# A change to a kernel

A Trainium2 kernel in raw Bass. Each change is traced through the code before it is run; then its result is given, and at the end why.

## The inputs

From the reference program:

~~~python
D_MODEL = 1024
BATCH = 1
SEQ = 512
DEPTH = 1
MEM_LEN = 256
CONV_WIDTH = D_MODEL // 2
CONV_K = 3
ATT_HEADS = 8
HEAD_DIM = 64
ATT_WIDTH = ATT_HEADS * HEAD_DIM
KV_GROUPS = 2
Q_PER_KV = ATT_HEADS // KV_GROUPS
KV_WIDTH = KV_GROUPS * HEAD_DIM
MIX_WIDTH = CONV_WIDTH + ATT_WIDTH
CMP_BLOCK = 32
CMP_STRIDE = 16
CMP_HIDDEN = 256
SLC_BLOCK = 64
N_SELECT = 16
WINDOW = 512
Q_BLOCK = 128
ROPE_THETA = 10000.0
X_HEADS = 4
X_HEAD_DIM = D_MODEL // X_HEADS
D_FF = -(-8 * D_MODEL // (3 * 256)) * 256
EPS = 1e-6
FORCE = 1e4
W_IN_COLS = 3 * CONV_WIDTH + ATT_WIDTH + 6 * KV_WIDTH + 3 * ATT_HEADS
GRID_W = 64
MEM_TOKENS = 256
MLSTM_HEADS = 4
MLSTM_QK_DIM = 64
MLSTM_V_DIM = 128
MLSTM_CHUNK = 64
MLSTM_CONV = 5
NA_HEADS = 8
NA_HEAD_DIM = 32
NA_WIN_ROWS = 8
NA_WIN_COLS = 16
MEM_HEADS = 4
MEM_HEAD_DIM = 64
N_BRANCH = 3
D_FF_2 = 4 * D_MODEL
MLSTM_QK_W = MLSTM_HEADS * MLSTM_QK_DIM
MLSTM_V_W = MLSTM_HEADS * MLSTM_V_DIM
NA_W = NA_HEADS * NA_HEAD_DIM
def setup_inputs(seed=0):
    out = dict(first_inputs(seed))
    for name, value in second_inputs(seed + 1).items():
        if name != "x":
            out[name + "_2"] = value
    return out
def setup_inputs(seed=0):
    import zlib
    import numpy as np
    out = dict(_drawn_inputs(seed))
    spreads = {}
    factors = {'pe_kc': 4.69,
     'conv_b_2': 8.0,
     'b_igate_2': 40.398,
     'g_mlstm_2': 3.849,
     'g_na_q_2': 8.0,
     'g_na_k_2': 8.0,
     'rpb_2': 48.682,
     'g_mem_2': 8.0,
     'g_mem_q_2': 8.0,
     'g_mem_k_2': 8.0}
    for name, (base, spread) in spreads.items():
        noise = np.random.default_rng([zlib.crc32(name.encode()), seed]).standard_normal(out[name].shape)
        drawn = base * np.exp(spread * noise) if base else spread * noise
        out[name] = __import__('jax').numpy.asarray(drawn.astype(out[name].dtype))
    for name, factor in factors.items():
        out[name] = (out[name] * factor).astype(out[name].dtype)
    return out
~~~

## The kernel

This version passes the check below. Parts that the changes do not touch are left out, as marked.

~~~python
from contextlib import ExitStack
import numpy as np
import concourse.bass as bass
from concourse import mybir
F32 = mybir.dt.float32
F32R = mybir.dt.float32r
I32 = mybir.dt.int32
ALU = mybir.AluOpType
ACT = mybir.ActivationFunctionType
X = mybir.AxisListType.X
P = 128
D, S, MEM = 1024, 512, 256
KT, ST, MT = D // P, S // P, MEM // P
EPS = 1e-6
HD = 64
# ... lines 16 to 27 left out
LOW = 512
# ... lines 29 to 33 left out
LH, LQ, LV = 4, 64, 128
MH, MD = 4, 64
HALVES = (slice(0, 64), slice(64, P))
QUARTERS = tuple(slice(32 * i, 32 * i + 32) for i in range(4))
ATT_ORDER = (0, 3, 1, 2)
# ... lines 39 to 54 left out
class Chunk:
    def __init__(self, group, srcs, kts, cols, split=True):
        self.group, self.srcs, self.kts, self.cols, self.split = group, srcs, kts, cols, split
# ... lines 58 to 62 left out
class Plan:
# ... lines 64 to 72 left out
        bank = self.banks[self.turn % len(self.banks)]
        self.turn += 1
        before = self.bank_owner.get(bank)
# ... lines 76 to 87 left out
    def group(self, name, mode, readers):
        g = self.groups[name] = Group(name, mode, readers)
        return g
    def columns(self, name, w, cols, readers="A", banks=None):
        g = self.group(name, "T", readers)
# ... lines 93 to 99 left out
    def rows(self, name, w, c0, halves, ntok, readers="A", k0=0, kts=8):
        g = self.group(name, "N", readers)
        for half in range(halves):
# ... lines 103 to 105 left out
            for i, part in enumerate(parts):
                r0 = (k0 + part[0]) * P
                src = w[r0:r0 + len(part) * P, c0 + 512 * half:c0 + 512 * half + 512]
# ... lines 109 to 112 left out
def make_plan(a):
# ... lines 114 to 118 left out
    g = p.group("gates", "G", "A")
# ... lines 120 to 122 left out
    for name in ("kc", "vc"):
        g = p.group("cmp_" + name, "C", "A")
# ... lines 125 to 142 left out
    for s, (k0, n) in enumerate(FF_PARTS):
        g = p.group(f"gu{s}", "T", "A")
# ... lines 145 to 157 left out
    g = p.group("if", "I", "A")
# ... lines 159 to 167 left out
    p.columns("gate2", w2, [2576 + b * D + cp * 256 for cp in range(4) for b in range(3)],
              banks={8: (3,), 9: (2,), 10: (0, 1)})
    p.use(0, 1, 2, 3)
    for cp in range(4):
        g = p.group(f"proj2_{cp}", "T", "V")
        cs = slice(cp * 256, cp * 256 + 256)
        c = Chunk(g, [(0, 4, 0, 256, a["w_proj_mlstm_2"][:, cs]), (4, 6, 0, 256, a["w_proj_na_2"][:, cs]),
                      (6, 8, 0, 256, a["w_proj_mem_2"][:, cs])], list(range(8)), 256)
# ... lines 176 to 184 left out
    for c in p.chunks:
        c.home = HOMES.get(c.group.name) if c is c.group.chunks[0] else None
        c.before = None
# ... lines 188 to 199 left out
    def tell(self, ins, sem, n=1):
        self.mark(ins, sem, n)
        self.eng.wait_ge(sem, self.count[sem.name])
# ... lines 203 to 205 left out
    def link(self, ins):
        self.tell(ins, self.chain)
def low_pieces(c):
    return 1 if c.group.mode == "I" else -(-len(c.kts) * c.cols // LOW)
# ... lines 210 to 223 left out
def program(nc, a, out):
# ... lines 225 to 234 left out
    with ExitStack() as ctx:
# ... lines 236 to 239 left out
        h = sb("h", [P, ST, D])
# ... lines 241 to 243 left out
        stage = sb("stage", [P, 2, D])
        qbuf = sb("qbuf", [P, 2, S])
        junk_at = nc.sbuf_base
        junk = sb("junk", [P, D], mybir.dt.bfloat16)
# ... lines 248 to 252 left out
        rms = sb("rms", [P, 64])
# ... lines 254 to 256 left out
        shared = sb("share", [P, 512 + D])
        share, share2 = shared[:, 0:512], shared[:, 512:512 + D]
# ... lines 259 to 278 left out
        kxT, vx = at("kxT", 69696, [P, KT, MEM]), at("vx", 61504, [P, MT, D])
# ... lines 280 to 282 left out
        ynat = at("ynat", 32832, [P, ST, D])
# ... lines 284 to 289 left out
        mem_nat = at("mem_nat", 61504, [P, MT, D])
# ... lines 291 to 313 left out
        gnat = [at("gain_natural", 49216, [P, D]), shared[:, 0:D]]
# ... lines 315 to 327 left out
        mem_nat2 = at("mem_nat2", 61504, [P, MT, D])
# ... lines 329 to 351 left out
        gpost = share2
# ... lines 353 to 355 left out
        bank = [ctx.enter_context(nc.psum_tensor(f"bank{i}", [P, S], F32)) for i in range(8)]
# ... lines 357 to 368 left out
        dense_done, dense_a, dense_v = sem("dense_done"), sem("dense_evac_act"), sem("dense_evac_dve")
        act_chain, dve_chain, pool_chain = sem("act_chain"), sem("dve_chain"), sem("pool_chain")
# ... lines 371 to 378 left out
        rms_done, xn_ready, tr_done = sem("rms_done"), sem("xn_ready"), sem("tr_done")
        q_ready, hi_done, lo_done, h_ready = sem("q_ready"), sem("hi_done"), sem("lo_done"), sem("h_ready")
# ... lines 381 to 418 left out
        gnat_in, y_sq = sem("gain_natural_in"), sem("y_squared")
        y_q, y_hi, y_lo, out_done = sem("y_q"), sem("y_hi"), sem("y_lo"), sem("out_done")
        block = ctx.enter_context(nc.Block())
        def evacuated(eng, n):
            for r, rank in plan.tiles[n][2].items():
                eng.wait_ge({"A": dense_a, "V": dense_v, "H": hid_q, "X": vx_taken, "N": n_in}[r], rank)
# ... lines 425 to 469 left out
        def mem_item(a):
            hd, qt = a // ST, a % ST
            return slice(MD * (hd % 2), MD * (hd % 2) + MD), hd, qt * P
# ... lines 473 to 486 left out
        def _(sp):
# ... lines 488 to 512 left out
            before = {
# ... lines 514 to 516 left out
                "ox": lambda: (post_gain("norm_x_post", h_ready, 4),
                               natural_gain(0, "norm_ffn_pre", xn_ready, ntile["hx", 3] + 1)),
                "down0": lambda: second_memory(),
                "gu2": lambda: (post_gain("norm_ffn_post", h_ready, 8),
# ... lines 521 to 535 left out
            def natural_gain(i, name, dead, count):
                sp.wait_ge(dead, count)
                sp.dma_start(gnat[i][:, :], a[name].rearrange("(o d) -> o d", o=1).broadcast_to([P, D]))\
# ... lines 539 to 542 left out
            def post_gain(name, dead, count):
                sp.wait_ge(dead, count)
                sp.dma_start(gpost[:, :], a[name].rearrange("(o d) -> o d", o=1).broadcast_to([P, D]))\
# ... lines 546 to 577 left out
            for c in plan.chunks:
# ... lines 579 to 581 left out
                if c is c.group.chunks[0] and c.group.name in before:
                    before[c.group.name]()
# ... lines 584 to 586 left out
                if c.group.name == "gate2":
                    i = c.group.chunks.index(c)
# ... lines 589 to 600 left out
                for k0, k1, c0, c1, src in c.srcs:
                    width = c.cols if c.group.mode != "I" else 16
# ... lines 603 to 606 left out
            for half in range(2):
                for j in range(ST):
                    evacuated(sp, G["dn3"].tiles[4 * half + j])
                    cs = slice(512 * half, 512 * half + 512)
                    sp.dma_start(ov[:, j, cs], h[:, j, cs]).then_inc(out_done, 16)
# ... lines 612 to 617 left out
        def split_slot(c, t):
            if t is raw:
                slot = raw[:, c.n % RAW, :]
                if c.group.mode == "I":
                    return slot[:, 0:P].rearrange("p (k q e) -> p k q e", q=4, e=4)
            else:
                slot = t[:, c.turn, :] if c.home is None else homes[c.home][t is wl][:, :]
                if c.group.mode == "I":
# ... lines 626 to 628 left out
        def _(pool):
# ... lines 630 to 648 left out
            def low_parts(upto):
                while done[0] < len(splits) and splits[done[0]].n <= upto:
                    c = splits[done[0]]
                    done[0] += 1
                    if c.group.mode == "I":
# ... lines 654 to 659 left out
                    if c.group.mode == "I":
# ... lines 661 to 663 left out
                    for o in range(0, width, LOW):
                        cs = slice(o, min(o + LOW, width))
                        ins = pool.tensor_tensor(low[:, cs], full[:, cs], high[:, cs], ALU.subtract)
# ... lines 667 to 679 left out
            for s in range(STEPS):
# ... lines 681 to 689 left out
                if ph is not None:
                    qt = ATT_ORDER[ph // 2]
                    pool.wait_ge(o_taken, ph + 1)
                    own.tell(pool.tensor_tensor(yatt[:, qt, :], yatt[:, qt, :], branch(ph), ALU.add), y_added)
            low_parts(G["qk2"].chunks[0].n)
            used(pool, G["if"].chunks[0])
            pool.wait_ge(h_ready, 12)
# ... lines 697 to 745 left out
        STATS = [("x", j) for j in range(4)] + [("mem", j) for j in range(2)] + [("att", j) for j in ATT_ORDER]
        for ph, nx in (("yo", "hx"), ("yx", "hf"), ("yf", "h2")):
            if ph == "yf":
                STATS += [("mem2", j) for j in range(2)]
            STATS += [k for j in range(ST) for k in ((ph, j), (nx, j))]
        STATS += [("h4", j) for j in range(4)]
# ... lines 752 to 767 left out
        def _(act):
            own = Own(act, act_chain)
            done = [0]
            def high(upto):
                while done[0] < len(splits) and splits[done[0]].n <= upto:
# ... lines 773 to 778 left out
                    if c.group.name == "vx" and c.home is not None:
                        act.wait_ge(pv_done, 2 * ST * PER_GROUP)
                    if c.group.name == "gu0" and c.home is not None:
                        act.wait_ge(x_out, 2 * XH)
                    if c.group.name == "up0" and c.home is not None:
                        group_used(act, "proj2_3")
                    if c.group.mode == "I":
                        act.wait_ge(spread_zero, 1)
                    own.tell(act.copy(split_slot(c, wh), split_slot(c, raw)), wh_done)
            def stat(key, src, width):
                i = STATS.index(key)
                if key[0] == "x":
                    act.wait_ge(x_in[key[1]], 16)
                r = rms[:, i:i + 1]
                own.link(act.activation(junk[:, 0:width], src, ACT.Square, accum_out=r))
                own.tell(act.activation(r, r, ACT.Sqrt, bias=eps_col[:, 0:1], scale=1.0 / width), rms_done)
# ... lines 795 to 820 left out
            def evac(group, write, between=None):
                g = G[group]
                for c in g.chunks:
                    high(c.n + 1)
                    for n, first, last, m, ks in c.tiles:
                        if last and "A" in plan.tiles[n][2]:
                            act.wait_ge(dense_done, n + 1)
                            write(g.tiles.index(n), tile_bank(n))
# ... lines 829 to 835 left out
            own.link(act.activation(rms[:, 63:64], eps_col[:, 0:1], ACT.Sqrt))
            stat(("x", 0), h[:, 0, :], D)
            high(0)
            stat(("x", 1), h[:, 1, :], D)
            hi(ntile["x", 0])
            stat(("x", 2), h[:, 2, :], D)
            high(1)
            hi(ntile["x", 1])
            stat(("x", 3), h[:, 3, :], D)
# ... lines 845 to 848 left out
            own.tell(act.activation(angk[:, :, :], ang[:, :, :], ACT.Sin, scale=0.5), rope_sin)
# ... lines 850 to 866 left out
            def pieces_out(ps):
                for c, k, q in ps:
                    if k == q == 0:
                        high(c.n + 1)
                    if q == 7 and c.group.name in copy_out:
                        n = c.tiles[k][0]
                        act.wait_ge(dense_done, n + 1)
                        own.tell(copy_out[c.group.name](c.group.tiles.index(n), tile_bank(n)), dense_a)
# ... lines 875 to 878 left out
            def conv_root():
                own.link(act.activation(rms[:, 63:64], eps_col[:, 0:1], ACT.Sqrt))
                act.wait_ge(conv_ss, 1)
                own.tell(act.activation(small[:, 40:44], bank[3][:, 0:ST], ACT.Sqrt, bias=eps_col[:, 0:1],
                                        scale=1.0 / 512), conv_rms)
                own.link(act.activation(rms[:, 63:64], eps_col[:, 0:1], ACT.Exp))
# ... lines 885 to 889 left out
            for c in range(ST):
# ... lines 891 to 893 left out
                own.tell(act.activation(pc[:, c % 2, :, 0:NCMP], scb[:, :, :], ACT.Exp, scale=HD ** -0.5), c_exp)
                pieces_out(cmp_pieces(c))
            def att_square(i):
                act.wait_ge(y_added, 2 * i + 2)
                k = STATS.index(("att", ATT_ORDER[i]))
                own.link(act.activation(junk[:, 0:S], yatt[:, ATT_ORDER[i], :], ACT.Square, accum_out=rms[:, k:k + 1]))
            for s in range(STEPS):
                if s < len(ITEMS):
# ... lines 902 to 904 left out
                    for g in range(GROUPS):
                        act.wait_ge(s_taken, 2 * s + g + 1)
                        own.tell(act.activation(prob[:, s % 2, g, 0:n], prob[:, s % 2, g, 0:n], ACT.Exp,
                                                bias=small[:, 4 * (s % 2) + g:4 * (s % 2) + g + 1],
                                                scale=-1.0,
# ... lines 910 to 921 left out
                if s == STAT_STEP:
                    act.wait_ge(mem_in, 16)
                    stat(("mem", 0), mem_nat[:, 0, :], D)
                    stat(("mem", 1), mem_nat[:, 1, :], D)
# ... lines 926 to 931 left out
                if s in (20, 21, 29):
                    att_square((20, 21, 29).index(s))
                if s == len(ITEMS):
                    k = STATS.index(("att", ATT_ORDER[0]))
                    own.tell(act.activation(rms[:, k:k + 3], rms[:, k:k + 3], ACT.Sqrt, bias=eps_col[:, 0:1],
                                            scale=1.0 / 512), rms_done, 3)
# ... lines 938 to 942 left out
            def post_halves(group, yname, hname, src_ready, following, later=None):
                g = G[group]
                summed = yname == "yf"
                def square(t, acc):
                    half, j = t // 4, t % 4
                    cs = slice(512 * half, 512 * half + 512)
                    n = g.tiles[t]
                    if summed and half == 0:
                        evacuated(act, n)
                        src = ynat[:, j, cs]
# ... lines 953 to 955 left out
                    own.tell(act.activation(junk[:, 0:512], src, ACT.Square, accum_out=acc), y_sq)
                for c in g.chunks[:2]:
                    high(c.n + 1)
                for j in range(ST):
                    square(j, rms[:, 56 + j:57 + j])
                    own.link(act.activation(rms[:, 56 + j:57 + j], rms[:, 56 + j:57 + j], ACT.Identity,
                                            bias=eps_col[:, 0:1], scale=1.0 / D))
                for c in g.chunks[2:]:
                    high(c.n + 1)
                for j in range(ST):
                    i = STATS.index((yname, j))
                    if j == ST - 1:
                        high(following.n + 1)
                    square(4 + j, rms[:, i:i + 1])
                    own.tell(act.activation(rms[:, i:i + 1], rms[:, i:i + 1], ACT.Sqrt, bias=rms[:, 56 + j:57 + j],
                                            scale=1.0 / D), rms_done)
                    if j:
                        hi(ntile[hname, j - 1])
                    residual_stat(hname, j, src_ready)
                if later:
                    high(later.n)
                hi(ntile[hname, 3])
            def residual_stat(hname, j, src_ready):
                act.wait_ge(h_ready, src_ready + j + 1)
                stat((hname, j), h[:, j, :], D)
# ... lines 981 to 1018 left out
            for s in range(3):
# ... lines 1020 to 1031 left out
                if s == 0:
                    act.wait_ge(mem2_in, 16)
                    stat(("mem2", 0), mem_nat2[:, 0, :], D)
                    stat(("mem2", 1), mem_nat2[:, 1, :], D)
                    evac("down0", lambda t, src: own.tell(
                        act.copy(ynat[:, t % 4, 512 * (t // 4):512 * (t // 4) + 512], src[:, :]), dense_a))
# ... lines 1038 to 1053 left out
            own.link(act.activation(gate_rows[:, 2, :], gate_rows[:, 2, :], ACT.Exp, scale=-1.0))
# ... lines 1055 to 1059 left out
            own.tell(act.activation(gate_rows[:, 5, :], gate_rows[:, 5, :], ACT.Exp, scale=-1.0), gr_em)
# ... lines 1061 to 1074 left out
            def n_root(i):
# ... lines 1076 to 1078 left out
                own.tell(act.activation(r, r, ACT.Sqrt, bias=eps_col[:, 0:1], scale=1.0 / (ND if i < 4 else MD)),
# ... lines 1080 to 1145 left out
            for g in range(NH * ST // 2 + 1):
# ... lines 1147 to 1150 left out
                if g < NH * ST // 2:
                    for s in (2 * g, 2 * g + 1):
                        n, o = item_keys(s), item_keys(s) * (s % 2)
                        act.wait_ge(a_taken, s + 1)
                        own.tell(act.activation(nprob[:, g % 2, o:o + n], nprob[:, g % 2, o:o + n], ACT.Exp,
                                                bias=small[:, s % 4:s % 4 + 1], scale=-1.0,
# ... lines 1157 to 1172 left out
            own.tell(act.activation(small[:, 16:32], small[:, 16:32], ACT.Sqrt, bias=eps_col[:, 0:1],
                                    scale=1.0 / LV), n_norm)
# ... lines 1175 to 1212 left out
            for j in range(ST):
                evacuated(act, G["out2"].tiles[j])
                own.link(act.activation(junk[:, 0:512], h[:, j, 0:512], ACT.Square,
                                        accum_out=rms[:, 56 + j:57 + j]))
                own.link(act.activation(rms[:, 56 + j:57 + j], rms[:, 56 + j:57 + j], ACT.Identity,
                                        bias=eps_col[:, 0:1], scale=1.0 / D))
            for j in range(ST):
                r = rms[:, STATS.index(("h4", j)):STATS.index(("h4", j)) + 1]
# ... lines 1221 to 1224 left out
                own.tell(act.activation(r, r, ACT.Sqrt, bias=rms[:, 56 + j:57 + j], scale=1.0 / D), rms_done)
# ... lines 1226 to 1244 left out
        def _(dve):
            own = Own(dve, dve_chain)
            def xn(phase, j, width):
                i = ntile[phase, j]
                k = STATS.index((phase, j))
                dve.wait_ge(rms_done, k + 1)
                own.link(dve.reciprocal(rms[:, k:k + 1], rms[:, k:k + 1]))
                if i >= 2:
                    dve.wait_ge(tr_done, NT[i - 2][3] + NT[i - 2][2])
                if phase in NATURAL:
                    dve.wait_ge(gnat_in, 16 * (NATURAL.index(phase) + 1))
                    own.tell(dve.scalar_tensor_tensor(out=stage[:, i % 2, :], in0=h[:, j, :], scalar=rms[:, k:k + 1],
                                                      in1=gnat[phase == "h4"][:, :], op0=ALU.mult, op1=ALU.mult),
                             xn_ready)
                    return
                dst = mem_nat[:, j, :] if phase == "mem" else stage[:, i % 2, 0:width]
                own.tell(dve.tensor_scalar(dst, SOURCES[phase][:, j, :], rms[:, k:k + 1], None, ALU.mult), xn_ready)
            def lows(phase, j):
                i = ntile[phase, j]
                for b in range(NT[i][2]):
                    r = NT[i][3] + b
                    dst, n = turned(i, b, 1)
                    top, _ = turned(i, b, 0)
                    dve.wait_ge(hi_done, r + 1)
                    own.tell(dve.tensor_tensor(dst, TB[r % 2][:, 0:n * P].rearrange("p (k t) -> p k t", k=n),
                                               top.bitcast(F32), ALU.subtract), lo_done)
# ... lines 1271 to 1291 left out
            def norm(phase, ntok, width):
                for j in range(ntok):
                    xn(phase, j, width)
# ... lines 1295 to 1297 left out
            def tile_in(name, t):
                n = G[name].tiles[t]
                dve.wait_ge(dense_done, n + 1)
                return tile_bank(n)
            dve.wait_ge(vec_tr, 1)
            own.link(dve.tensor_copy(gcol[:, 0:8], SB[1][:, 0:8]))
            norm("x", ST, D)
# ... lines 1305 to 1312 left out
            own.link(dve.tensor_scalar(angk[:, :, :], ang[:, :, :], float(1 / (2 * np.pi)), MAGIC, ALU.mult, ALU.add))
            own.link(dve.tensor_scalar(angk[:, :, :], angk[:, :, :], -MAGIC, None, ALU.add))
            for part in TWO_PI:
                own.link(dve.scalar_tensor_tensor(out=ang[:, :, :], in0=angk[:, :, :], scalar=-part, in1=ang[:, :, :],
                                                  op0=ALU.mult, op1=ALU.add))
# ... lines 1318 to 1321 left out
            for o in (0, 32):
                own.link(dve.tensor_scalar(cosT[:, :, o:o + 32], angk[:, :, :], -2.0, 1.0, ALU.mult, ALU.add))
# ... lines 1324 to 1332 left out
            def rope_q(j):
# ... lines 1334 to 1339 left out
                def add(tt, x, y):
                    s4 = lambda z: z.rearrange("p (g t) d -> p g t d", g=GROUPS)
                    own.tell(tt(out_v, s4(x), s4(y), ALU.add), rot_ready)
                rotate(add, src, 8, j)
            def rope_k(j):
                evacuated(dve, G["kv"].tiles[j])
                dve.wait_ge(rot_tr, 4 + j - 1)
                for br in range(2):
                    src = kvn[:, j, 256 * br:256 * br + P].rearrange("p (g d) -> p g d", g=GROUPS)
                    dst = qrot[:, j % 2, br * P:br * P + P].rearrange("p (g d) -> p g d", g=GROUPS)
                    def add(tt, x, y, dst=dst, br=br):
                        ins = tt(dst, x, y, ALU.add)
                        own.tell(ins, rot_ready) if br else own.link(ins)
                    rotate(add, src, GROUPS, j)
# ... lines 1354 to 1361 left out
            for i, f in enumerate((fk, fv)):
                src = tile_in("kcvc", i)
                for g in range(GROUPS):
                    ps = slice(HD * g, HD * g + HD)
                    for odd in range(2):
                        s = src[ps, odd:odd + 1]
                        tokens = bass.AP(s.tensor, s.offset, [[s.ap[0][0], HD], [2, CMP // 2], [CSTRIDE, NCMP]])
                        ins = dve.tensor_tensor(f[HD * odd:HD * odd + HD, :, g * NCMP:(g + 1) * NCMP], tokens,
                                                bc(peT[ps, i, odd::2, None], [HD, CMP // 2, NCMP]), ALU.add)
                        own.tell(ins, dense_v) if g == odd == 1 else own.link(ins)
# ... lines 1372 to 1386 left out
            for hh in range(4):
                ps = slice(32 * hh, 32 * hh + 32)
                own.tell(dve.tensor_copy(vbd[ps, :, hh, :], TB[1][ps, 0:P].rearrange("p (g d) -> p g d", g=GROUPS)),
                         cmp_kv_in)
            def kc_add(tt, x, y):
                own.tell(tt(kcr[0:NCMP, :].rearrange("p (g d) -> p g d", g=GROUPS), x, y, ALU.add), kc_rot)
# ... lines 1393 to 1403 left out
            def conv(ct):
                src = tile_in("xin", ct)
                evacuated(dve, G["cg"].tiles[ct])
                own.tell(dve.tensor_tensor(zT[:, ct, 2:S + 2], zT[:, ct, 2:S + 2], src[:, :], ALU.mult), dense_v)
                w = lambda k: gcol[:, COL["conv_w"] + 4 * k + ct:COL["conv_w"] + 4 * k + ct + 1]
                own.link(dve.tensor_scalar(qbuf[:, 0, :], zT[:, ct, 0:S], w(0), None, ALU.mult))
                for k in (1, 2):
                    own.link(dve.scalar_tensor_tensor(out=qbuf[:, 0, :], in0=zT[:, ct, k:S + k], scalar=w(k),
                                                      in1=qbuf[:, 0, :], op0=ALU.mult, op1=ALU.add))
                evacuated(dve, G["bg"].tiles[ct])
                own.tell(dve.tensor_tensor(yconv[:, ct, :], qbuf[:, 0, :], bgT[:, ct, :], ALU.mult), conv_y)
            def conv_inverse():
                dve.wait_ge(conv_rms, 1)
                own.link(dve.reciprocal(small[:, 40:44], small[:, 40:44]))
# ... lines 1418 to 1427 left out
            for c in range(ST):
# ... lines 1429 to 1431 left out
                for g in range(GROUPS):
                    own.link(dve.tensor_tensor(scb[:, 4 * g:4 * g + 4, :],
                                               SB[g][:, 0:4 * NCMP].rearrange("p (h j) -> p h j", h=4),
                                               bc(cmask[:, c, None, :], [P, 4, NCMP]), ALU.add))
                own.link(dve.tensor_reduce(small[:, 16:24], scb[:, :, :], X, ALU.max))
                own.tell(dve.tensor_tensor(scb[:, :, :], scb[:, :, :], bc(small[:, 16:24, None], [P, 8, NCMP]),
                                           ALU.subtract), c_shift)
                dve.wait_ge(c_exp, c + 1)
                own.link(dve.tensor_reduce(small[:, 24:32], pc[:, c % 2, :, 0:NCMP], X, ALU.add))
                own.link(dve.reciprocal(small[:, 24:32], small[:, 24:32]))
                own.link(dve.tensor_tensor(small[:, 32:40], small[:, 24:32], gates[:, c, 0:24:3], ALU.mult))
                if c == 0:
                    own.link(dve.tensor_scalar(small[:, 32:40], small[:, 32:40], small[:, 95:96], None, ALU.mult))
                dve.wait_ge(c_tr, c + 1)
                if c:
                    dve.wait_ge(c_out, c)
                own.tell(dve.tensor_copy(pcT[:, :, :], TB[0][:, 0:2 * P].rearrange("p (g q) -> p g q", g=2)), c_trin)
                dve.wait_ge(c_out, c + 1)
                own.tell(dve.tensor_tensor(yatt[:, c, :].rearrange("p (h d) -> p h d", h=8),
                                           bank[3][:, :].rearrange("p (h d) -> p h d", h=8),
                                           bc(small[:, 32:40, None], [P, 8, HD]), ALU.mult), c_used)
            def branch_out(ph):
                qt, br = ATT_ORDER[ph // 2], ph % 2
                dve.wait_ge(s_exp, 8 * ph + 8)
                den, scale = small[:, 16 + 8 * (ph % 2):24 + 8 * (ph % 2)], small[:, 32:40]
                own.link(dve.reciprocal(scale, den))
                own.link(dve.tensor_tensor(scale, scale, gates[:, qt, 1 + br:24:3], ALU.mult))
                dve.wait_ge(pv_done, 4 * ph + 4)
                if ph >= 2:
                    dve.wait_ge(y_added, ph - 1)
                v = lambda z: z.rearrange("p (h d) -> p h d", h=8)
                return dve.tensor_tensor(v(branch(ph)), v(bank[2 + br][:, :]), bc(scale[:, :, None], [P, 8, HD]), ALU.mult)
            for s in range(STEPS):
                if s < len(ITEMS):
                    qt = ITEMS[s][0]
                    n = (qt + 1) * P
                    if s >= 2:
                        dve.wait_ge(pt_done, 2 * s - 2)
                    dve.wait_ge(s_done, 2 * s + 2)
                    for g in range(GROUPS):
                        o = 4 * (s % 2) + g
                        own.tell(dve.tensor_tensor_reduce(
                            out=prob[:, s % 2, g, 0:n], in0=SB[g][:, 0:n], in1=causal[:, 512 - n:512],
                            scale=-HD ** -0.5, scalar=3e38, op0=ALU.add, op1=ALU.min, accum_out=small[:, o:o + 1]),
                            s_taken)
                if CONV_STEP <= s < CONV_STEP + 4:
                    conv(s - CONV_STEP)
                if SUM_STEP + 2 <= s < SUM_STEP + 4:
                    conv_scaled(2 * (s - SUM_STEP - 2))
                if 1 <= s <= len(ITEMS):
                    i = s - 1
                    k = ITEMS[i][0] + 1
                    dve.wait_ge(pt_done, 2 * i + 2)
                    if i >= 2:
                        dve.wait_ge(pv_done, i - 1)
                    own.tell(dve.tensor_copy(probT[:, i % 2, 1, 0:k, :],
                                             TB[1][:, 0:k * P].rearrange("p (k q) -> p k q", k=k)), pt_v)
                if branch_step(s) is not None:
                    own.tell(branch_out(branch_step(s)), o_taken)
                if s == STAT_STEP + 1:
                    xn("mem", 0, D)
                    xn("mem", 1, D)
                if s == SUM_STEP + 1:
                    conv_inverse()
                if MEM_STEP + 1 <= s < MEM_STEP + 3:
                    ql("mem", s - MEM_STEP - 1)
            first, second, third, last = ATT_ORDER
            xn("att", first, 512)
            own.link(branch_out(2 * ST - 1))
            dve.wait_ge(y_added, 2 * ST - 1)
            own.tell(dve.tensor_tensor(yatt[:, last, :], yatt[:, last, :], branch(2 * ST - 1), ALU.add), o_taken)
            xn("att", second, 512)
            ql("att", first)
            xn("att", third, 512)
            ql("att", second)
            xn("att", last, 512)
            ql("att", third)
            ql("att", last)
            def post_halves(group, yname, hname, gains, squared):
                g = G[group]
# ... lines 1512 to 1545 stand in the diff
            def attention(scores, mx, exp_, normed, tr, pts, outs, prob_, probT_, items, final):
                for it in range(items):
                    c = it % 2
                    dve.wait_ge(scores, it + 1)
                    if it >= 2:
                        dve.wait_ge(exp_, it - 1)
                    own.tell(dve.tensor_reduce(small[:, c:c + 1], SB[c][:, 0:MEM], X, ALU.max, negate=True), mx)
                    dve.wait_ge(exp_, it + 1)
                    own.link(dve.reciprocal(small[:, 4 + c:5 + c], small[:, 2 + c:3 + c]))
                    own.tell(dve.tensor_scalar(prob_[:, c, :], prob_[:, c, :], small[:, 4 + c:5 + c], None, ALU.mult),
                             normed)
                    if it % 4 == 0 and it:
                        copy_t(it // 4 - 1, tr, pts, outs, probT_)
                    if it % 4 == 2 and it > 4:
                        final(it // 4 - 1)
                copy_t(items // 4 - 1, tr, pts, outs, probT_)
                final(items // 4 - 1)
            def copy_t(hd, tr, pts, outs, probT_):
                sem_out, per_head = outs
                dve.wait_ge(tr, ST * (hd + 1))
                if hd:
                    dve.wait_ge(sem_out, per_head * hd)
                own.tell(dve.tensor_copy(probT_[:, 1, :], TB[1][:, :]), pts)
            def x_low(hd):
                for dt in range(2):
                    dve.wait_ge(x_hi, 2 * hd + dt + 1)
                    own.tell(dve.tensor_tensor(oxTl[:, 2 * hd + dt, :], bank[2 + dt][:, :],
                                               oxTh[:, 2 * hd + dt, :].bitcast(F32), ALU.subtract), x_lo)
            attention(x_scores, x_max, x_exp, x_norm, x_tr, x_ptv, (x_out, 2), xprob, xprobT, XH * ST,
                      x_low)
            post_halves("ox", "yx", "hf", 2, 8)
            ht = 0
            def hid_low():
                dve.wait_ge(hid_hi, ht + 1)
                k = HID_SLOT[ht] if ht < 22 else (ht - 22) % 8
                own.tell(dve.tensor_tensor(hidl[:, k, :], qbuf[:, ht % 2, :], hidh[:, k, :].bitcast(F32),
                                           ALU.subtract), hid_lo)
            for s in range(3):
                for c in G[f"gu{s}"].chunks:
                    evacuated(dve, c.tiles[0][0])
                    n = c.tiles[1][0]
                    dve.wait_ge(dense_done, n + 1)
                    own.tell(dve.tensor_tensor(qbuf[:, ht % 2, :], silu[:, ht % 2, :], tile_bank(n)[:, :], ALU.mult),
                             hid_q)
                    hid_low()
                    ht += 1
                if s == 0:
                    xn("mem2", 0, D)
                    xn("mem2", 1, D)
                    ql("mem2", 0)
                    ql("mem2", 1)
                    continue
                for t in range(8 if s == 1 else 0):
                    if t == 0:
                        evacuated(dve, G["down0"].tiles[7])
                    half, j = t // 4, t % 4
                    src = tile_in(f"down{s}", t)
                    y = ynat[:, j, 512 * half:512 * half + 512]
                    own.tell(dve.tensor_tensor(y, y, src[:, :], ALU.add), dense_v)
            post_halves("down2", "yf", "h2", 3, 16)
            R = gate_rows
            evacuated(dve, G["if"].tiles[0])
            dve.wait_ge(ifb_in, 64)
            own.link(dve.tensor_scalar(R[:, 0, :], R[:, 0, :], small[0:36, 88:89], None, ALU.add))
            own.link(dve.tensor_scalar(R[:, 1, :], R[:, 1, :], small[0:36, 89:90], None, ALU.add))
            own.tell(dve.scalar_tensor_tensor(out=R[:, 2, :], in0=R[:, 1, :], scalar=-1.0, in1=R[:, 1, :],
                                              op0=ALU.mult, op1=ALU.max), gr_lin)
            own.link(dve.memset(R[:, 3:5, :], 0.0))
            for ct in range(4):
                w = lambda k: gcol[:, COL["conv_w_2"] + 4 * k + ct:COL["conv_w_2"] + 4 * k + ct + 1]
                cb = gcol[:, COL["conv_b_2"] + ct:COL["conv_b_2"] + ct + 1]
                evacuated(dve, G["qk2"].tiles[ct])
                own.link(dve.tensor_scalar(qkT[:, ct, :], qkc[:, ct, 0:S], w(0), cb, ALU.mult, ALU.add))
                for k in range(1, 5):
                    ins = dve.scalar_tensor_tensor(out=qkT[:, ct, :], in0=qkc[:, ct, k:S + k], scalar=w(k),
                                                   in1=qkT[:, ct, :], op0=ALU.mult, op1=ALU.add)
                    own.tell(ins, qk_conv) if k == 4 else own.link(ins)
            dve.wait_ge(gr_ln, 1)
            own.link(dve.scalar_tensor_tensor(out=R[:, 1, :], in0=R[:, 1, :], scalar=0.0, in1=R[:, 2, :],
                                              op0=ALU.min, op1=ALU.subtract))
            fw, bw = slice(0, 4), slice(32, 36)
            for ps, step in ((fw, 1), (bw, -1)):
                own.link(dve.tensor_tensor_scan(R[ps, 3, ::step], bc(ones[ps, 0:1], [4, S]), R[ps, 1, ::step], 0.0,
                                                ALU.mult, ALU.add))
# ... lines 1630 to 1634 left out
            own.tell(dve.tensor_tensor(R[:, 5, :], R[:, 3, :], R[:, 4, :], ALU.add), gr_max)
# ... lines 1636 to 1650 left out
            def head_sum(i):
# ... lines 1652 to 1662 left out
                own.tell(dve.tensor_reduce(head_roots(i)[:, 0:heads], sq.rearrange("p (h d) -> p h d", h=heads), X,
                                           ALU.add), n_raw)
            def head_norm(i):
# ... lines 1666 to 1670 left out
                own.link(dve.reciprocal(r, r))
# ... lines 1672 to 1712 left out
            def l_result(it):
# ... lines 1714 to 1722 left out
                own.link(dve.reciprocal(den, den))
                for tt in range(ST):
# ... lines 1725 to 1729 left out
                    else:
                        ins = dve.scalar_tensor_tensor(out=y, in0=o, scalar=r, in1=y, op0=ALU.mult, op1=ALU.add)
# ... lines 1732 to 1737 left out
            def m_scaled(a):
                c = a % 2
                dve.wait_ge(m_exp, a + 1)
                own.link(dve.reciprocal(small[:, 4 + c:5 + c], small[:, 2 + c:3 + c]))
# ... lines 1742 to 1747 left out
            for it in range(2 * LH + 1):
                if it < 2 * LH:
# ... lines 1750 to 1753 left out
                    for si in range(ST):
                        off, n, t0 = span(d, si)
                        a_s = acol[:, 0, si, 32 * d + hd:32 * d + hd + 1]
                        own.tell(dve.tensor_scalar(decay[:, it % 2, off:off + n], maxb[:, it % 2, t0:t0 + n], a_s, 0.0,
                                                   ALU.add, ALU.min), l_shift)
# ... lines 1759 to 1778 left out
            for g in range(NH * ST // 2 + 1):
                if g < NH * ST // 2:
                    for s in (2 * g, 2 * g + 1):
# ... lines 1782 to 1787 left out
                        own.tell(dve.tensor_tensor_reduce(
                            out=nprob[:, g % 2, o:o + n], in0=QB[s % 4][:, 0:n],
                            in1=(edge_bias if qt == EDGE else inner_bias)[hd], scale=-1.0,
                            scalar=3e38, op0=ALU.add, op1=ALU.min, accum_out=small[:, s % 4:s % 4 + 1]), a_taken)
# ... lines 1792 to 1801 left out
                if 11 <= g < 11 + ST:
# ... lines 1803 to 1805 left out
                    own.tell(dve.tensor_reduce(small[:, 16 + LH * j:16 + LH * j + LH],
                                               square.rearrange("p (h d) -> p h d", h=LH), X, ALU.add), n_raw)
            dve.wait_ge(n_norm, 11)
            own.link(dve.reciprocal(small[:, 16:32], small[:, 16:32]))
# ... lines 1810 to 1816 left out
            own.link(dve.reciprocal(small[:, 32:64], small[:, 32:64]))
            for half, o in enumerate((hraw, bank[3][:, :])):
                r = small[:, 32 + 16 * half:48 + 16 * half]
                ins = dve.tensor_tensor(
                    hna[:, :, 4 * ND * half:4 * ND * half + 4 * ND].rearrange("p q (h d) -> p q h d", h=4),
                    o.rearrange("p (q h d) -> p q h d", q=ST, h=4),
                    bc(r.rearrange("p (q h) -> p q h", q=ST)[:, :, :, None], [P, ST, 4, ND]), ALU.mult)
                own.tell(ins, xn_ready, ST) if half else own.link(ins)
# ... lines 1825 to 1828 left out
            for j in range(ST):
                lows("hm", j)
# ... lines 1831 to 1843 left out
            for cp in range(4):
                for m in range(2):
                    dve.wait_ge(gate_ready, 2 * cp + m + 1)
                    gate = [g[:, k, :] for g, b0, b1 in sg(2 * cp + m) for k in range(b1 - b0)]
                    for b in range(3):
                        src = tile_in(f"proj2_{cp}", 3 * m + b)
                        dst = qbuf[:, m, :] if b == 0 else stage[:, 0, (b - 1) * S:b * S]
                        own.tell(dve.tensor_tensor(dst, gate[b], src[:, :], ALU.mult), dense_v)
                    own.link(dve.tensor_tensor(qbuf[:, m, :], qbuf[:, m, :], stage[:, 0, 0:S], ALU.add))
                    own.tell(dve.tensor_tensor(qbuf[:, m, :], qbuf[:, m, :], stage[:, 0, S:2 * S], ALU.add), y_q)
# ... lines 1854 to 1856 left out
            def onto_h(name, t):
                half, j = t // 4, t % 4
                src = tile_in(name, t)
                y = h[:, j, 512 * half:512 * half + 512]
                own.tell(dve.tensor_tensor(y, y, src[:, :], ALU.add), dense_v)
            for t in range(4):
                onto_h("out2", t)
            for j in range(ST):
                onto_h("out2", 4 + j)
                if j:
                    lows("h4", j - 1)
                xn("h4", j, D)
            lows("h4", 3)
# ... lines 1870 to 1879 left out
        def _(pe):
# ... lines 1881 to 1913 left out
            def last_half(c, xh, xl, phase, onto=None):
                def add_row(j):
                    t = G[onto].tiles[ST + j]
                    evacuated(pe, t)
                    pe.matmul(tile_bank(c[3].tiles[j][0])[:, :], ident[:, :], ynat[:, j, S:D], start=False, stop=False)
# ... lines 1919 to 1944 left out
            def low_ready(c, k):
                need = low_before[c.n] + (1 if c.group.mode == "I" else -(-(k + 1) * c.cols // LOW))
# ... lines 1947 to 1949 left out
            def product(c, k_tile, xh, xl, ntok=S, piece=None, part=None, between=None):
                if True:
                    g = c.group
# ... lines 1953 to 1963 left out
                    for n, first, last, m, ks in c.tiles[k_tile:k_tile + 1]:
# ... lines 1965 to 1978 left out
                        elif g.mode == "N":
                            js = slice(m * P, (m + 1) * P)
# ... lines 1981 to 1989 left out
                        elif piece is None:
                            cs = slice(m * P, (m + 1) * P)
                            for q, k in enumerate(ks):
                                pe.matmul(ps[:, t0:t1], ch[:, k, cs], xh[:, k, t0:t1], start=q == 0, stop=False)
                                pe.matmul(ps[:, t0:t1], ch[:, k, cs], xl[:, k, t0:t1], start=False, stop=False)
                            for q, k in enumerate(ks):
                                low_ready(c, k)
                                mm = pe.matmul(ps[:, t0:t1], cl[:, k, cs], xh[:, k, t0:t1], start=False,
                                               stop=q == len(ks) - 1)
                        else:
                            for q, k in enumerate(ks):
                                if piece != q:
                                    continue
                                cs = slice(m * P, (m + 1) * P)
                                low_ready(c, k)
                                mm = three(ps[:, t0:t1], ch[:, k, cs], cl[:, k, cs], xh[:, k, t0:t1],
# ... lines 2006 to 2012 left out
            def x_pieces(ps):
                for c, k, q in ps:
                    if c.group.name == "kx":
# ... lines 2016 to 2096 left out
            for c in range(ST):
                if c:
                    pe.wait_ge(c_shift, c)
                for t in range(PER_GROUP):
                    for g in range(GROUPS):
                        ps = slice(HD * g, HD * g + HD)
# ... lines 2103 to 2123 left out
            for s in range(STEPS):
                if s < len(ITEMS):
# ... lines 2126 to 2129 left out
                    for g in range(GROUPS):
                        ps = slice(HD * g, HD * g + HD)
# ... lines 2132 to 2309 left out
            for it in range(2 * LH + 1):
# ... lines 2311 to 2315 left out
                if it < 2 * LH:
# ... lines 2317 to 2322 left out
                    ps = slice(LQ * (hd % 2), LQ * (hd % 2) + LQ)
# ... lines 2324 to 2356 left out
            def window_scores(g):
# ... lines 2358 to 2365 left out
                for s in (2 * g, 2 * g + 1):
                    hd, qt = window(s)
                    q = s % 4
                    ps = slice(ND * q, ND * q + ND)
# ... lines 2370 to 2380 left out
            def window_values(s, weights):
                hd, qt = window(s)
                vs = slice(hd * ND, (hd + 1) * ND)
# ... lines 2384 to 2449 left out
def kernel(**inputs):
# ... lines 2451 to 2460 left out
    out = nc.dram_tensor("out_0", (1, S, D), F32, kind="ExternalOutput").ap()
# ... lines 2462 to 2464 left out
~~~

## The check

Each version is built for the chip and then run in the instruction-level simulator with its race detector on. The run must end, and the outputs must be finite and agree with the reference within bounds. A version can fail by a data race, a semaphore race, a deadlock, NaN or inf, wrong values, a read of memory that it has not written, or a refusal by the build. The simulator fills memory that was never written with NaN and refuses most reads of bytes that still belong to an earlier tile. The race detector takes semaphore waits and drains, with what follows from them, as order. Queue order serves between TensorE's matmuls and transposes, except in the row-tile case below; on another engine it does not order a compute instruction's write after an earlier compute instruction's read, whatever the distance. It also counts as data races, when nothing orders them, two engines on one PSUM bank and 32-partition quadrant, reads included; two matmuls from different row tiles of one tiling mode into one bank and quadrant; and two Pool instructions in which different Q7 cores both read or both write the same 16 partitions, the cores being counted from each operand's start partition. A wait on an engine's compute instruction covers its earlier compute instructions. Most reads of SBUF or PSUM bytes last written under another tensor's name are refused, padding included.

## Change 1, to the kernel above

~~~diff
--- before.py
+++ after.py
@@ -1512,34 +1512,37 @@
                 summed = yname == "yf"
                 dve.wait_ge(gpost_in, 16 * gains)
                 def take(t):
-                    half, j = t // 4, t % 4
-                    cs = slice(512 * half, 512 * half + 512)
-                    y = ynat[:, j, cs]
-                    if summed and half == 0:
+                    y = ynat[:, t, 0:S]
+                    if summed:
                         own.tell(dve.tensor_tensor(y, y, tile_in(group, t)[:, :], ALU.add), dense_v)
                 def scale(t):
-                    half, j = t // 4, t % 4
-                    cs = slice(512 * half, 512 * half + 512)
-                    y = ynat[:, j, cs]
+                    y = ynat[:, t, 0:S]
                     dve.wait_ge(y_sq, squared + t + 1)
-                    if summed and half == 0:
-                        own.link(dve.tensor_tensor(y, y, gpost[:, cs], ALU.mult))
+                    if summed:
+                        own.link(dve.tensor_tensor(y, y, gpost[:, 0:S], ALU.mult))
                     else:
-                        own.tell(dve.tensor_tensor(y, tile_in(group, t)[:, :], gpost[:, cs], ALU.mult), dense_v)
+                        own.tell(dve.tensor_tensor(y, tile_in(group, t)[:, :], gpost[:, 0:S], ALU.mult), dense_v)
+                def scale_last(j):
+                    own.link(dve.tensor_tensor(ynat[:, j, S:D], tile_in(group, ST + j)[:, :], gpost[:, S:D], ALU.mult))
+                def residual(j):
+                    k = STATS.index((yname, j))
+                    dve.wait_ge(rms_done, k + 1)
+                    own.tell(dve.reciprocal(rms[:, k:k + 1], rms[:, k:k + 1]), dense_v)
+                    own.tell(dve.scalar_tensor_tensor(out=h[:, j, :], in0=ynat[:, j, :], scalar=rms[:, k:k + 1],
+                                                      in1=h[:, j, :], op0=ALU.mult, op1=ALU.add), h_ready)
                 for t in range(ST):
                     take(t)
                 for t in range(ST):
                     scale(t)
-                for j in range(ST):
-                    k = STATS.index((yname, j))
-                    take(4 + j)
-                    scale(4 + j)
-                    dve.wait_ge(rms_done, k + 1)
-                    own.link(dve.reciprocal(rms[:, k:k + 1], rms[:, k:k + 1]))
-                    own.tell(dve.scalar_tensor_tensor(out=h[:, j, :], in0=ynat[:, j, :], scalar=rms[:, k:k + 1],
-                                                      in1=h[:, j, :], op0=ALU.mult, op1=ALU.add), h_ready)
-                    if j:
-                        lows(hname, j - 1)
+                scale_last(0)
+                residual(0)
+                scale_last(1)
+                xn(hname, 0, D)
+                for j in range(1, ST):
+                    if j > 1:
+                        scale_last(j)
+                    residual(j)
+                    lows(hname, j - 1)
                     xn(hname, j, D)
                 lows(hname, 3)
             post_halves("out", "yo", "hx", 1, 0)
~~~

### Trace

1. The diff is one hunk, inside the DVE `post_halves`.
- `take(t)`: only the first half, `ynat[:, t, 0:S]`, plus bank `tile_in(group, t)` when summed; increments `dense_v`.
- `scale(t)`: only the first half; waits `y_sq`; uses `gpost[:, 0:S]`.
- New `scale_last(j)`: reads PSUM `tile_in(group, ST + j)` and `gpost[:, S:D]`, writes `ynat[:, j, S:D]`; uses `own.link`; has no `y_sq` wait.
- New `residual(j)`: waits `rms_done`; the reciprocal now increments `dense_v`; writes `h[:, j, :]`; increments `h_ready`.
- Loop: `scale_last(0)`, `residual(0)`, `scale_last(1)`, `xn(hname, 0)`, then j = 1..3.

2. First half. With S = 512, the old slice for half 0 was 0:512, equal to `0:S`. For t = 0..3 the old `summed and half == 0` reduces to `summed`. The instructions and waits (`y_sq` at squared+1..squared+4) are the same as before. The old `take(4 + j)` emitted nothing, since its condition needed half 0.

3. Values in the second half. The old `scale(4 + j)` wrote `ynat[:, j, 512:1024]` = bank of tile 4+j times `gpost[:, 512:1024]`, in both the summed and the unsummed case. `scale_last(j)` does the same with `S:D` = 512:1024. Coverage: `scale_last` runs for j = 0 and 1 before the loop and for 2 and 3 in it. Each comes before `residual(j)`, and `own.link` waits on `dve_chain`, so the read of `ynat[:, j, :]` follows the write. The operands are one PSUM input, one SBUF input and an SBUF output, all fp32 [128, 512], which is legal on VectorE.

4. Waits dropped. The old `scale(4 + j)` began with `dve.wait_ge(y_sq, squared + t + 1)` for t = 4+j. In the call `post_halves("out", "yo", "hx", 1, 0)` these were values 5, 6, 7, 8; for "ox" 13..16; for "down2" 21..24. `scale_last` keeps only the wait inside `tile_in`: `dve.wait_ge(dense_done, n + 1)`, which orders it after the matmuls alone.

5. What does `y_sq` guard? On ACT, `square(t, acc)` ends in `own.tell(act.activation(junk[:, 0:512], src, ACT.Square, accum_out=acc), y_sq)`. `src` is `ynat[:, j, cs]` only under `summed and half == 0`. The other branch, lines 953 to 955, is left out. The printed lines still fix its source: `n = g.tiles[t]` is computed for both branches; the old DVE code wrote `ynat[:, j, 512:1024]` only after the `y_sq` wait, already multiplied by the gain; so for half 1 the raw product exists only in the bank of tile n. ACT's `square(4 + j)` therefore reads that bank, and `scale_last(j)` reads the same bank over all 128 partitions.

6. Trip j = 0 of "out". DVE's last `y_sq` wait is in `scale(3)`, value 4, which covers `square(0..3)`. ACT then runs the Identity for j = 3, `high` for chunks 2 onward, and `square(4, rms[:, i:i + 1])`, the fifth `y_sq` increment. DVE runs `scale_last(0)` once `dense_done` reaches tile 4's n+1. Is DVE's read after ACT's? No wait on `y_sq` 5 or on `rms_done` for ("yo", 0) precedes it; that `rms_done` wait is in `residual(0)`, one instruction later. Could PE carry the order? PE writes tile 4 before either read, so `dense_done` cannot imply `square(4)`.

7. The other direction: does ACT's `square(4)` follow `scale_last(0)`? `scale_last` increments only `dve_chain`, and no printed ACT line waits on it. The next DVE increments, `dense_v` and `h_ready` in `residual(0)`, come after `dve.wait_ge(rms_done, k + 1)`, which needs ACT's Sqrt after `square(4)`. An ACT wait on those before `square(4)` would be circular. The two reads are unordered either way. The Trainium skill, page "PSUM — Partial Sum Buffer", states that a ScalarE read with a VectorE read on one bank and quadrant raises a collision, reads against reads included, and the check counts this as a data race.

8. Remaining trips. `scale_last(1)` follows `residual(0)`, whose wait covers the Sqrt for ("yo", 0), not `square(5)`. ACT reaches `square(5)` after `residual_stat(hname, 0)` waits `h_ready` 1, which comes before `scale_last(1)` on DVE, so both reads are released by the same event: unordered. For j = 2: DVE has waited `rms_done` for ("hx", 1) in `xn`; ACT's `square(6)` comes after that stat, and nothing later from DVE gates it except possibly `hi(hname, ...)`, which is left out. j = 3 has the same shape. All three calls of `post_halves` share this.

9. `dense_v` counts. Unsummed: four from `scale`, four from the reciprocals, 8 as before. Summed: four from `take`, four from the reciprocals, 8 as before. The order of tiles is kept, so ranks in `evacuated` match. Does the release of tile 4+j still cover both readers? The reciprocal follows `scale_last(j)` through the link and follows `rms_done` k+1, which follows `square(4 + j)`. PE's reuse of the bank is safe.

10. Same-engine neighbours. `own.tell` waits on `dense_v` itself, so the `scalar_tensor_tensor` reads `rms[:, k]` after the reciprocal completes. `scale_last(1)` writes `ynat[:, 1, S:D]`, disjoint from what `residual(0)` read. In the summed case PE's `add_row` reads `ynat[:, j, S:D]` into the tile; `dense_done` for that tile covers that read before the overwrite, as the wait stands in `tile_in`.

11. Deadlock. DVE order after the change: `residual(0)`, `scale_last(1)`, `xn(0)`, `residual(1)`, `lows(0)`, `xn(1)`, `scale_last(2)`. The old order had `scale(5)` after `xn(0)`; now it is before. It waits for PE's tile 5. Does tile 5 need `xn(hname, 0)`? Its bank needs an earlier tile evacuated and its weights need ACT's `high` for `g.chunks[2:]`, issued before `square(4)`. The PE ordering lines are left out; the printed lines show no cycle. `h_ready`, `xn_ready`, `lo_done` and `rms_done` counts are unchanged.

12. Weighing. Values, counts and bank release hold. The fault is the lost `y_sq` wait: ACT's `square(4 + j)` and DVE's `scale_last(j)` read one PSUM bank with no order between them. It is met first at j = 0 of `post_halves("out", ...)`, and it is structural, so it does not depend on the schedule. The remaining doubt is the omitted branch of `square`, whose source step 5 derives from the printed lines. The forecast is a data race from a PSUM bank conflict.

Verdict before the run: it fails with a data race (chance of passing: 5 in 100).

### Result

The version failed with a data race.

~~~text
PsumBankConflict: PSUM bank conflict (core 0): Activation READ(bank0) and the earlier DVE READ(bank0) both use PSUM bank 0, partitions 0-31, and nothing orders them: the earlier instruction is DVE instruction #385 and engine Activation is only synchronized with DVE instructions through #382.
Prior Instruction I-5427 : DVE TensorTensor wait:S[dense_done]>=38 out=[dt.float32@ynat_64_set+512:[[4096, 128], [1, 512]]] in=[dt.float32@bank0_set:[[512, 128], [1, 512]], dt.float32@share_set+1024:[[1536, 128], [1, 512]]] op=AluOpType.mult  update:S[dve_chain]++1
Current Instruction I-2460 : ACT Activation wait:S[dense_done]>=38 out=[dt.bfloat16@junk_set:[[1024, 128], [1, 512]], dt.float32@rms_set+10:[[64, 128], [1, 1]]] in=[dt.float32@bank0_set:[[512, 128], [1, 512]], 0, 1, 0] func=ActivationFunctionType.Square  update:S[y_squared]++1
~~~

## Trying a fix

Step 6 found it. The DVE TensorTensor writing ynat+512 is `scale_last(0)`; the ACT Square with `rms_set+10`, column ("yo", 0), is `square(4)`. Both wait only for dense_done 38 and read bank0. `scale_last` must regain its `y_sq` wait, for every j.

~~~diff
--- before.py
+++ after.py
@@ -1524,4 +1524,5 @@
                         own.tell(dve.tensor_tensor(y, tile_in(group, t)[:, :], gpost[:, 0:S], ALU.mult), dense_v)
                 def scale_last(j):
+                    dve.wait_ge(y_sq, squared + ST + j + 1)
                     own.link(dve.tensor_tensor(ynat[:, j, S:D], tile_in(group, ST + j)[:, :], gpost[:, S:D], ALU.mult))
                 def residual(j):
~~~

Counts squared+5 to squared+8 put each DVE bank read after ACT's square of that tile. The early `scale_last(1)` needs `square(5)`, which waits for `h_ready` from `residual(0)` but comes before `hi` of tile 0, so `xn(hname, 0)` is not needed and no cycle forms. Releasing the bank at the reciprocal remains safe. The main doubt is a cycle through left-out PE lines, because that release now comes later. Chance of passing: 91 in 100.

The patched version passed the check.

The run confirms that the `y_sq` wait ends the conflict without a deadlock; it was not run on a chip. This cures the fault: all four trips get the wait, in all three calls. It gives up the overlap of the two bank reads; the new order and later `dense_v` stay. "must regain its `y_sq` wait" is too strong: the wait stood in `scale(4 + j)`, and the `rms_done` wait placed earlier would order the pair too.

## Why change 1 failed

The rule comes from the Trainium skill, page "PSUM — Partial Sum Buffer": two engines that access one bank and quadrant at the same time collide, reads against reads included. Before the change, `dve.wait_ge(y_sq, squared + t + 1)` in `scale(4 + j)` held DVE until ACT's Square had finished.

A chip would be harmed when the reads overlap, likely since one event releases both: that page reports status 1004 and mostly wrong data for colliding readers.

The trace in hindsight. The forecast was right, and steps 4 to 7 decided it. Step 5 inferred ACT's source across left-out lines; the message confirms it.

Step 8 is false in "except possibly `hi(hname, ...)`": no `hi` stands between the stat for ("hx", 1) and `square(6)`; `hi(ntile[hname, 1])` follows `square(6)`. Its "`h_ready` 1" rested on an unprinted `src_ready`, and its races for j = 1..3 are not shown by the run; the added wait covers them.

Step 10's `add_row` claim and step 11 rested partly on left-out PE lines. The patched version keeps `scale_last(1)` before `xn(hname, 0, D)` and the `dense_v` increment on the reciprocal, and it passed, which settles the deadlock doubt in the simulator.

To carry over. When a helper that reads a PSUM tile is split or rewritten, list the waits of the old helper and check that each other engine's access to that bank, where it touches the same quadrant, is still ordered against the new read; a shared wait on the matmul's semaphore orders neither reader against the other.
